# A change to a kernel

A Trainium2 kernel in raw Bass. Each change is traced through the code before it is run; then its result is given, and at the end why.

## The inputs

From the reference program:

~~~python
D_MODEL = 1024
BATCH = 1
SEQ = 512
DEPTH = 1
CHUNK = 64
EPS = 1e-6
GMLP_BLOCK = 128
GMLP_GROUPS = 4
GMLP_GROUP_DIM = 128
GMLP_WIDTH = GMLP_GROUPS * GMLP_GROUP_DIM
HG_HEADS = 8
HG_DK = 128
HG_DV = D_MODEL // HG_HEADS
HG_WIDTH = HG_HEADS * HG_DK
HG_VWIDTH = HG_HEADS * HG_DV
N_BRANCH = 2
D_FF = 4 * D_MODEL
IN_SPLITS = (GMLP_WIDTH, GMLP_WIDTH, HG_WIDTH, HG_WIDTH, HG_VWIDTH, HG_VWIDTH, D_MODEL, D_MODEL)
IN_COLS = sum(IN_SPLITS)
DEPTH_2 = 2
N_A = DEPTH_2 // 2
N_B = DEPTH_2 - N_A
N_HEADS = 16
HEAD_DIM = D_MODEL // N_HEADS
CONV_W = 3
D_FF_2 = 2816
Q_BLOCK = 128
_drawn_inputs = setup_inputs
def setup_inputs(seed=0):
    out = dict(first_inputs(seed))
    for name, value in second_inputs(seed + 1).items():
        if name != "x":
            out[name + "_2"] = value
    return out
def setup_inputs(seed=0):
    import zlib
    import numpy as np
    out = dict(_drawn_inputs(seed))
    spreads = {}
    factors = {'gmlp_ln_g': 3.265,
     'gmlp_ln_b': 8.0,
     'gmlp_bs': 2.757,
     'hg_norm_g': 2.942,
     'attn_norm_2': 3.383,
     'ffn_norm_2': 5.384,
     'kv_norm_2': 28.985,
     'k_norm_2': 31.997,
     'q_norm_2': 27.439}
    for name, (base, spread) in spreads.items():
        noise = np.random.default_rng([zlib.crc32(name.encode()), seed]).standard_normal(out[name].shape)
        drawn = base * np.exp(spread * noise) if base else spread * noise
        out[name] = __import__('jax').numpy.asarray(drawn.astype(out[name].dtype))
    for name, factor in factors.items():
        out[name] = (out[name] * factor).astype(out[name].dtype)
    return out
~~~

## The kernel

This version passes the check below. Parts that the changes do not touch are left out, as marked.

~~~python
from contextlib import ExitStack, contextmanager
import numpy as np
import concourse.bass as bass
from concourse import mybir
P = 128
SEQ = 512
D = 1024
DT = D // P
GROUPS = 4
HEADS_H = 8
D_FF1 = 4 * D
FF1_CHUNKS = D_FF1 // D
D_FF2 = 2816
FF2_TILES = D_FF2 // P
FF2_CHUNKS = (8, 8, 6)
HEADS_A = 16
HEAD_DIM = 64
EPS = 1e-6
BLK = SEQ // P
HALVES = (64, 32, 16, 8, 4, 2, 1)
LEVELS = len(HALVES)
NEG = -1e30
EXP_AND_LOG = 6
ARENA = 17328
RING = 3
FEED = 2
FILL = {0: [("zu", i) for i in range(4)], 8: [("gb", 6), ("gb", 7), ("upa", 0), ("upa", 1), ("upa", 2)]}
# ... lines 28 to 31 left out
ORDER = [("zv", i) for i in range(4)]
# ... lines 33 to 40 left out
AT = {key: i for i, key in enumerate(ORDER)}
START = {name: i for (name, n), i in AT.items() if n == 0}
N_PANELS = len(ORDER)
LEVEL_GROUPS = ((0, 1), (2, 3), (4, 5), (6,))
GROUPS_L = len(LEVEL_GROUPS)
CONST_COLS, LATE_COLS, PARAM_COLS = {}, {}, {}
# ... lines 47 to 51 left out
N_CONST = _at
LATE = _at = CONST_COLS["reset"][0]
# ... lines 54 to 56 left out
N_LATE = _at - LATE
# ... lines 58 to 64 left out
N_PARAM = _at
# ... lines 66 to 70 left out
    def __init__(self, eng, sem):
        self.eng, self.sem, self.n = eng, sem, 0
    def done(self, ins):
        ins.then_inc(self.sem, 1)
        self.n += 1
        return ins
    def wait(self):
        self.eng.wait_ge(self.sem, self.n)
def build(nc, xT, panels, const, late, param, rows, ws, outT):
    F, R, BF = mybir.dt.float32, mybir.dt.float32r, mybir.dt.bfloat16
    ALU, AX = mybir.AluOpType, mybir.AxisListType
    ACT = mybir.ActivationFunctionType
    ctx = ExitStack()
    with ctx:
        def sb(name, shape, dt=F):
            return ctx.enter_context(nc.sbuf_tensor(name, shape, dt))
        def sem(name):
            return ctx.enter_context(nc.semaphore(name))
# ... lines 89 to 96 left out
        A, B = (a_hi, a_lo), (b_hi, b_lo)
# ... lines 98 to 104 left out
        def c(name):
            a, n = (CONST_COLS if name in CONST_COLS else LATE_COLS)[name]
            return consts[:, a:a + n]
        def gain(name, i=0):
            a, _ = PARAM_COLS[name]
            return params[:, a + i:a + i + 1]
        used = [0]
        def take(*shape):
            n = int(np.prod(shape))
            a = used[0]
            used[0] += n
            assert used[0] <= ARENA, used[0]
            v = arena[:, a:a + n]
            if len(shape) == 2:
                v = v.rearrange("p (a n) -> p a n", a=shape[0])
            return v
# ... lines 121 to 131 left out
        used[0] = after_ln
        qk = take(2 + LEVELS, SEQ)
        first_sq = qk[:, 0:DT, :]
        z, za, g, cum, cum_r = take(SEQ), take(SEQ), take(SEQ), take(SEQ), take(SEQ)
        q, k, vT, silu_o = take(SEQ), take(SEQ), take(SEQ), take(2, SEQ)
        z_o = take(SEQ)
        v_nat, k_nat, scores = take(BLK, P), take(BLK - 1, P), take(BLK, P)
        state = k_nat
        chunk_decay = take(BLK)
# ... lines 141 to 158 left out
        OFF_P = [0, 128, 384, 768]
        OFF_T = [0, 5 * P, 8 * P, 4 * P]
# ... lines 161 to 168 left out
        ps = ctx.enter_context(nc.psum_tensor("ps", [P, 8, SEQ], F))
# ... lines 170 to 210 left out
        def bank_of(p):
            return p if p < GROUPS else p % 2
        def even(buf):
            return buf.rearrange("p (j c n) -> p j c n", j=BLK // 2, c=2)[:, :, 0, :]
        def odd(buf):
            return buf.rearrange("p (j c n) -> p j c n", j=BLK // 2, c=2)[:, :, 1, :]
        def odd_back(buf):
            return buf.rearrange("p (j c n) -> p j c n", j=BLK // 2, c=2)[:, :, 1, ::-1]
        def halves_of(buf):
            return [buf[:, i * SEQ // 2:(i + 1) * SEQ // 2].rearrange("p (j n) -> p j n", j=BLK // 2) for i in (0, 1)]
        block = ctx.enter_context(nc.Block())
        S = START
        SCORES = {(0, 3): (2, 0), (0, 2): (3, 0), (0, 0): (3, 384), (0, 1): (4, 0),
                  (1, 3): (5, 0), (1, 2): (6, 0), (1, 0): (6, 384), (1, 1): (7, 0)}
        SCORE_ORDER = [(side, b) for b in (3, 2, 0, 1) for side in (0, 1)]
        SOFTMAX_ORDER = [(side, b) for side in (0, 1) for b in (3, 2, 0, 1)]
        SCORES_BEFORE = (1, 5, 5, 7, 7, 7, 7, 8)
        MAXIMA_BEFORE = (1, 3, 3, 4, 5, 7, 7, 8)
        TURNED = [(2, [(0, 0, 0)]), (3, [(0, 3, 0), (0, 1, P)]), (5, [(1, 0, 0)]), (6, [(1, 3, 0), (1, 1, P)]),
                  (7, [(0, 2, 0), (1, 2, 2 * P)])]
        def half_of(side):
            return slice(side * HEAD_DIM, (side + 1) * HEAD_DIM)
        @block.sync
        def _(sp):
            def load(p):
                if p >= RING:
                    sp.wait_ge(w_low, p - RING + 1)
                sp.dma_start(w_raw[:, p % RING, :], panels[p]).then_inc(w_in[p % RING], 16)
# ... lines 239 to 261 left out
        def _(pool):
            def low(p):
                if p >= N_PANELS:
                    return
                pool.wait_ge(w_high, p + 1)
                if p >= RING:
                    pool.wait_ge(made, p - RING + 1)
                nc.gpsimd.tensor_tensor(w_lo[:, p % RING, :], w_raw[:, p % RING, :], w_hi[:, p % RING, :].bitcast(F),
                                        ALU.subtract).then_inc(w_low, 1)
            for p in range(N_PANELS):
                low(p)
        @block.scalar
        def _(act):
            steps = Steps(act, act_steps)
            def high(p):
                if p >= N_PANELS:
                    return
                act.wait_ge(w_in[p % RING], 16 * (p // RING + 1))
                if p >= RING:
                    act.wait_ge(made, p - RING + 1)
                nc.scalar.copy(w_hi[:, p % RING, :], w_raw[:, p % RING, :]).then_inc(w_high, 1)
            def split(dst, src, scale=None):
                return nc.scalar.activation(dst, src, ACT.Copy, scale=1.0 if scale is None else scale)
            def load_exp_and_log():
                act.add_instruction(mybir.InstLoadActFuncSet(
                    name=nc.get_next_instruction_name(), act_func_set_id=EXP_AND_LOG, ins=[], outs=[]))
            def root(r, src, inv_n, dst):
                act.wait_ge(sums_ready, r + 1)
                nc.scalar.activation(dst, src, ACT.Ln, bias=c("eps"), scale=inv_n).then_inc(sums_read, 1)
                act.wait_ge(sums_read, r + 1)
                nc.scalar.activation(dst, dst, ACT.Exp, scale=-0.5).then_inc(root_ready, 1)
            def stream_root(r):
                load_exp_and_log()
                root(r, ps[:, 7, :], 1.0 / D, inv_rms[:, :])
            def log_sigmoid_part(dst, src, done):
                steps.done(nc.scalar.activation(dst, src, ACT.Abs))
                steps.wait()
                steps.done(nc.scalar.activation(dst, dst, ACT.Exp, scale=-1.0))
                steps.wait()
                nc.scalar.activation(dst, dst, ACT.Ln, bias=1.0).then_inc(done, 1)
            def square_x(s, m):
                if s > 0 or m >= 2:
                    act.wait_ge(summed, 8 * s + m - 1)
                nc.scalar.activation(squares[:, m % 2, :], x[:, m, :], ACT.Square).then_inc(squared, 1)
            def split_x(m, name, to):
                split(to[0][:, m, :], x[:, m, :], gain(name, m)).then_inc(x_high, 1)
            load_exp_and_log()
            act.wait_ge(param_in, 16)
# ... lines 310 to 318 left out
            def gelu(t, panel):
                act.wait_ge(evicted, AT[panel] + 1)
                nc.scalar.activation(t, t, ACT.Gelu).then_inc(gelu_done, 1)
# ... lines 322 to 328 left out
            def norm_gmlp():
                act.wait_ge(ln_var, BLK)
                steps.done(nc.scalar.activation(ln_root[:, :], ln_mv[:, :, 1], ACT.Ln, bias=c("eps")))
                steps.wait()
                nc.scalar.activation(ln_inv[:, :], ln_root[:, :], ACT.Exp, scale=-0.5).then_inc(ln_rooted, 1)
            def split_gmlp(groups):
                for gr in groups:
                    act.wait_ge(y_a, gr + 1)
                    split(gm_hi[:, gr, :], zu[:, gr, :]).then_inc(gm_high, 1)
            def head(h, a):
# ... lines 339 to 373 left out
                if h is not None:
                    act.wait_ge(q_arg, h + 1)
                    nc.scalar.activation(za[:, :], za[:, :], ACT.Exp).then_inc(q_sig, 1)
                    act.wait_ge(spans_done, h * 3 + 1)
                    nc.scalar.activation(qk[:, 0, :], qk[:, 0, :], ACT.Exp).then_inc(decays_done, 1)
                high(p + 5)
                if h in (3, 4):
                    split_gmlp((0, 1) if h == 3 else (2, 3))
                if h is not None:
                    act.wait_ge(spans_done, h * 3 + 2)
                    nc.scalar.activation(qk[:, 2:6, :], qk[:, 2:6, :], ACT.Exp).then_inc(decays_done, 1)
                if a is not None:
                    act.wait_ge(o_made, a + 1)
                    nc.scalar.activation(o_sq[:, :], ps[:, 7, :], ACT.Square).then_inc(o_squared, 1)
                if h is not None:
                    act.wait_ge(spans_done, h * 3 + 3)
                    nc.scalar.activation(qk[:, 6:, :], qk[:, 6:, :], ACT.Exp).then_inc(decays_done, 1)
                    nc.scalar.activation(qk[:, 1, :], cum[:, :], ACT.Exp)
                    nc.scalar.activation(chunk_decay[:, :], cum[:, P - 1:SEQ:P], ACT.Exp).then_inc(decays_done, 1)
                fill = FILL[h] if h is not None else FILL[HEADS_H][4:]
# ... lines 394 to 416 left out
            for m in range(DT):
# ... lines 418 to 420 left out
                split(a_hi[:, m, :], y[:, m, :]).then_inc(hid_high, 1)
            def residual(p0, s, name, to):
                for m in range(DT):
                    high(p0 + m + FEED)
                    act.wait_ge(evicted, p0 + m + 1)
                    square_x(s, m)
                    split_x(m, name, to)
            residual(S["out1"], S_FFN, "norm_ffn", B)
            def ff1_up(ch):
                p0 = S["ff1"] + 16 * ch
                for m in range(DT):
                    high(p0 + m + FEED)
                    if ch == 0 and m == 0:
                        stream_root(R_FFN)
                    act.wait_ge(hid_raw, 8 * ch + (m + 1))
                    split(a_hi[:, m, :], relu_sq[:, m % 2, :]).then_inc(hid_high, 1)
# ... lines 437 to 493 left out
            def root_k(m):
                if m > 0:
                    act.wait_ge(k_normed, m)
                root(R_K + m, ps[:, 7, :], 1.0 / HEAD_DIM, k_inv[:, :])
            act.wait_ge(late_in, 16)
            split(halves_r, c("halves")).then_inc(halves_made, 1)
# ... lines 500 to 523 left out
            def forget_rows():
                act.wait_ge(log_done, 1)
                split(forget, log_c).then_inc(forget_high, 1)
            def softmax(a):
                for (side, b), before in zip(SOFTMAX_ORDER, MAXIMA_BEFORE):
                    bk, at = SCORES[side, b]
                    act.wait_ge(maxed, a * 2 * BLK + before)
                    nc.scalar.activation(prob[side][:, OFF_P[b]:OFF_P[b] + P * (b + 1)], ps[:, bk, at:at + P * (b + 1)],
                                         ACT.Exp, bias=row_neg[:, side * BLK + b:side * BLK + b + 1],
                                         accum_out=row_sum[:, side * BLK + b:side * BLK + b + 1]).then_inc(exped, 1)
            def copy_prob(a):
                for side in range(2):
                    act.wait_ge(turned_p, a * len(TURNED) + 2 * side + 1)
                    nc.scalar.copy(prob_t[:, side, 0:SEQ], ps[:, 5 if side else 2, :]).then_inc(copied_even, 1)
                act.wait_ge(turned_p, a * len(TURNED) + 5)
                nc.scalar.copy(prob_t[:, :, OFF_T[2]:], ps[:, 7, :].rearrange("p (s n) -> p s n", s=2)).then_inc(copied_even, 1)
            def pair(m, a):
                p = S["qg"] + 2 * m if m is not None else None
                if a is not None:
                    softmax(a)
                if m is not None:
# ... lines 545 to 549 left out
                    high(p + FEED + 1)
                    root(R_Q + m, ps[:, 4, :], 1.0 / HEAD_DIM, q_inv[:, :])
                if a is not None:
                    copy_prob(a)
# ... lines 554 to 563 left out
            for m in range(DT):
                pair(m, m - 1 if m > 0 else None)
            high(S["out3"] + FEED)
            pair(None, DT - 1)
            for m in range(DT):
                if m > 0:
# ... lines 570 to 575 left out
        def _(dve):
            v = nc.vector
            steps = Steps(dve, dve_steps)
            def link(ins):
                steps.done(ins)
                steps.wait()
            def bank(p):
                return ps[:, bank_of(p), :]
            def wait_made(p):
                dve.wait_ge(made, p + 1)
            def scale_out(dst, p):
                wait_made(p)
                return v.tensor_tensor(dst, bank(p), inv_rms[:, :], ALU.mult)
            def wait_root(r):
                dve.wait_ge(root_ready, r + 1)
            def sum_squares(s, m):
# ... lines 592 to 601 left out
                else:
                    dve.wait_ge(summed, 8 * s + m)
                    v.tensor_tensor(sum_sq[:, :], sum_sq[:, :], squares[:, m % 2, :], ALU.add).then_inc(summed, 1)
            def low_x(n, m, name, to):
                dve.wait_ge(x_high, 8 * n + m + 1)
                v.scalar_tensor_tensor(to[1][:, m, :], x[:, m, :], gain(name, m), to[0][:, m, :].bitcast(F),
                                       ALU.mult, ALU.subtract).then_inc(x_low, 1)
            def low_hid(count, m, src, to):
                dve.wait_ge(hid_high, count)
                v.tensor_tensor(to[1][:, m, :], src, to[0][:, m, :].bitcast(F),
                                ALU.subtract).then_inc(hid_low, 1)
            def residual(p0, s, n, name, to):
                for m in range(DT):
                    wait_made(p0 + m)
                    if s == S_FFN:
                        dve.wait_ge(x_again[m], 16)
                    v.tensor_tensor(x[:, m, :], x[:, m, :], bank(p0 + m), ALU.add).then_inc(evicted, 1)
                    if s is not None:
                        sum_squares(s, m)
                    low_x(n, m, name, to)
            v.memset(scores[:, :, :], 0.0).then_inc(scores_clear, 1)
            dve.wait_ge(param_in, 16)
            for m in range(DT):
# ... lines 625 to 633 left out
            def layer_norm(b):
                v.tensor_scalar(vn[:, b, :], ps[:, 2 + b, :], ln_mv[:, b, 0:1], ln_inv[:, b:b + 1],
                                ALU.subtract, ALU.mult).then_inc(v_normed, 1)
            def gmlp_bias():
                dve.wait_ge(ws_summed, 1)
                for gr in range(GROUPS):
                    at = slice(gr * P, (gr + 1) * P)
                    steps.done(v.scalar_tensor_tensor(mix_bias[:, at], ps[:, 7, at], gain("ln_b", gr), rows_sb[:, at],
                                                      ALU.mult, ALU.add))
                steps.wait()
            def gmlp_stats():
                for b in range(BLK):
                    dve.wait_ge(v_turned, b + 1)
                    link(v.bn_stats(ln_stats[:, b, :], ps[:, 2 + b, :]))
                    v.bn_aggr(ln_mv[:, b, :], ln_stats[:, b, :]).then_inc(ln_var, 1)
            def gmlp_out(gr):
                dve.wait_ge(mixed, gr + 1)
                bias = mix_bias[:, gr * P:(gr + 1) * P].unsqueeze(1).broadcast_to([P, BLK, P])
                v.scalar_tensor_tensor(zv[:, gr, :].rearrange("p (b n) -> p b n", b=BLK),
                                       ps[:, 2 + gr, :].rearrange("p (b n) -> p b n", b=BLK),
                                       gain("ln_g", gr), bias, ALU.mult, ALU.add).then_inc(mixed_read, 1)
            def gmlp_gate(gr):
                dve.wait_ge(mixed_read, gr + 1)
                dve.wait_ge(gelu_done, GROUPS + gr + 1)
                v.tensor_tensor(zu[:, gr, :], zu[:, gr, :], zv[:, gr, :], ALU.mult).then_inc(y_a, 1)
            def low_gmlp(gr):
                dve.wait_ge(gm_high, gr + 1)
                v.tensor_tensor(gm_lo[:, gr, :], zu[:, gr, :], gm_hi[:, gr, :].bitcast(F),
                                ALU.subtract).then_inc(gm_low, 1)
            def take_levels(gr, a):
# ... lines 664 to 666 left out
                masks = c("levels").bitcast(mybir.dt.uint8)
                for at, n in enumerate(LEVEL_GROUPS[gr]):
                    half = HALVES[n]
                    got = ps[:, 4 + gr % 2, at * 2 * P:(at + 1) * 2 * P]
                    if n == 0:
                        by_chunk = got.rearrange("p (j c n) -> p j c n", j=BLK // 2, c=2)
                        to = scores[:, :, half:P].rearrange("p (j c) n -> p j c n", c=2)
                        v.tensor_copy(to[0:half, :, 0, :], by_chunk[0:half, :, 0, :])
                        ins = v.tensor_copy(to[half:P, :, 1, :], by_chunk[half:P, :, 1, :])
                    else:
                        dst = scores[:, :, :].rearrange("p b (s t h) -> p b s t h", t=2, h=half)[:, :, :, 1, :]
                        ins = v.copy_predicated(
                            dst, masks[:, n * P:(n + 1) * P].unsqueeze(1).broadcast_to([P, BLK // 2, P]),
                            got.rearrange("p (b s h) -> p b s h", b=BLK, h=half))
                    link(ins)
                if gr == 1:
                    dve.wait_ge(diag_made, a + 1)
                    link(v.copy_predicated(
                        scores[:, :, :],
                        c("diagonal").bitcast(mybir.dt.uint8).unsqueeze(1).broadcast_to([P, BLK // 2, 2 * P]),
                        ps[:, 6, :].rearrange("p (b n) -> p b n", b=BLK)))
                v.engine_nop().then_inc(level_taken, 1)
            def states(a):
                dve.wait_ge(kv_made, a + 1)
                link(v.tensor_copy(state[:, 0, :], ps[:, 3, 0:P]))
                for n in range(1, BLK - 1):
                    ins = v.scalar_tensor_tensor(state[:, n, :], state[:, n - 1, :], chunk_decay[:, n:n + 1],
                                                 ps[:, 3, n * P:(n + 1) * P], ALU.mult, ALU.add)
                    if n < BLK - 2:
                        link(ins)
                ins.then_inc(states_done, 1)
            cum_k = g
            def key_order(buf, first, across, half, column=1):
                steps = [[across, 2], [2 * half, SEQ // (4 * half)], [column, half]]
                return bass.AP(buf.tensor, buf.offset + first, [buf.ap[0]] + steps)
            def turn_back():
                for i, part in enumerate((even, odd_back)):
                    v.tensor_copy(halves_of(cum_r)[i], part(cum))
                    ins = v.tensor_tensor(halves_of(cum_k)[i], part(cum), part(za), ALU.subtract)
                ins.then_inc(cum_keyed, 1)
            def span(n):
                if n == 0:
                    last = bass.AP(cum_r.tensor, cum_r.offset + P - 1, [cum_r.ap[0], [P + 1, 2], [P, 2], [0, P]])
                    return v.tensor_tensor(qk[:, 0, :].rearrange("p (c j n) -> p c j n", c=2, j=2), last,
                                           cum_k.rearrange("p (c j n) -> p c j n", c=2, j=2), ALU.subtract)
                half = HALVES[n - 1]
                lv = qk[:, 1 + n, :]
                cu = cum[:, :].rearrange("p (b s h) -> p b s h", s=2, h=half)
                v.tensor_tensor(key_order(lv, 0, half, half), key_order(cum_r, half - 1, SEQ // 2 + 1, half, 0),
# ... lines 716 to 719 left out
            def decay_queries(tiles):
                for n in tiles:
                    half = HALVES[n - 1]
                    lv = qk[:, 1 + n, SEQ // 2:SEQ].rearrange("p (s h) -> p s h", h=half)
                    qv = q[:, :].rearrange("p (b s h) -> p b s h", s=2, h=half)[:, :, 1, :]
                    v.tensor_tensor(lv, lv, qv, ALU.mult).then_inc(queries_decayed, 1)
            def fill_out(p):
                name, m = ORDER[p]
                if name == "upa":
                    wait_made(p)
                    dve.wait_ge(gate_a, m + 1)
                    v.tensor_tensor(y[:, m, :], y[:, m, :], bank(p), ALU.mult).then_inc(evicted, 1)
                else:
                    scale_out({"zu": zu, "ga": y, "gb": gb}[name][:, m, :], p).then_inc(evicted, 1)
            def head(h, a):
# ... lines 735 to 819 left out
                if h is not None:
                    dve.wait_ge(decays_done, h * 4 + 4)
                    v.tensor_tensor(qk[:, 1, :], qk[:, 1, :], q[:, :], ALU.mult).then_inc(queries_decayed, 1)
                else:
                    fill_out(p + 3)
# ... lines 825 to 853 left out
            def ff1_up(ch):
                p0 = S["ff1"] + 16 * ch
                for m in range(DT):
                    if ch == 0 and m == 0:
                        wait_root(R_FFN)
                    scale_out(relu[:, m % 2, :], p0 + m).then_inc(evicted, 1)
                    dve.wait_ge(evicted, p0 + (m + 1))
                    v.scalar_tensor_tensor(relu_sq[:, m % 2, :], relu[:, m % 2, :], 0.0, relu[:, m % 2, :],
                                           ALU.max, ALU.mult).then_inc(hid_raw, 1)
                    low_hid(8 * ch + (HID_FF1 + m + 1), m, relu_sq[:, m % 2, :], A)
# ... lines 864 to 893 left out
            def convolve(dst, src, taps):
                link(v.tensor_scalar(dst, src[:, 2:SEQ + 2], taps[2], None, ALU.mult))
                link(v.scalar_tensor_tensor(dst, src[:, 1:SEQ + 1], taps[1], dst, ALU.mult, ALU.add))
                return v.scalar_tensor_tensor(dst, src[:, 0:SEQ], taps[0], dst, ALU.mult, ALU.add)
# ... lines 898 to 918 left out
                        convolve(conv_u[:, j, :], padded[:, j, :],
                                 [gain(f"conv_{l}", m + (t * FF2_TILES + t0)) for t in range(3)]).then_inc(conv_done, 1)
                        scale_out(conv_t[:, j, :], p + 1).then_inc(evicted, 1)
                        dve.wait_ge(evicted, p + 2)
                        dve.wait_ge(silu_done, m + (l * FF2_TILES + t0 + 1))
                        v.tensor_tensor(conv_o[:, j, :], conv_u[:, j, :], conv_t[:, j, :],
                                        ALU.mult).then_inc(hid_raw, 1)
                        low_hid(m + (hid0 + t0 + 1), m, conv_o[:, j, :], B if l else A)
                    p0 += 2 * size
                    t0 += size
                    last = n == len(FF2_CHUNKS) - 1
                    if last and l == 0:
                        residual(p0, S_ATTN1, X_KV, "kv", B)
                    else:
                        for m in range(DT):
                            wait_made(p0 + m)
                            v.tensor_tensor(x[:, m, :], x[:, m, :], bank(p0 + m), ALU.add).then_inc(evicted, 1)
                    p0 += DT
            ffn(0)
            wait_root(R_ATTN1)
            def low_sq(n, src):
                dve.wait_ge(sq_high, n + 1)
                v.tensor_tensor(sq_lo, src, sq_hi.bitcast(F), ALU.subtract).then_inc(sq_low, 1)
            def norm_k(m):
                wait_root(R_K + m)
                v.scalar_tensor_tensor(k_all[:, m, :], k_raw[:, m % 2, :], gain("k_norm"), k_inv[:, :],
                                       ALU.mult, ALU.mult).then_inc(k_normed, 1)
            for m in range(DT):
                if m >= 2:
                    dve.wait_ge(k_normed, m - 1)
                scale_out(k_raw[:, m % 2, :], S["k"] + m).then_inc(evicted, 1)
                if m > 0:
                    norm_k(m - 1)
                low_sq(m, k_sq[:, m % 2, :])
            for m in range(DT):
                if m >= 2:
                    dve.wait_ge(v_spread, m - 1)
                scale_out(v_raw[:, m % 2, :], S["v"] + m).then_inc(evicted, 1)
                if m == 0:
                    norm_k(DT - 1)
                if m > 0:
                    low_x(X_Q, m - 1, "attn_1", A)
            low_x(X_Q, DT - 1, "attn_1", A)
            p = S["f"]
            wait_made(p)
            v.tensor_tensor(logit, bank(p), inv_rms[:, :], ALU.mult).then_inc(evicted, 1)
            dve.wait_ge(evicted, p + 1)
            link(v.tensor_scalar(logit, logit, gain("b_f"), None, ALU.add))
            v.scalar_tensor_tensor(logit_a, logit, -1.0, logit, ALU.mult, ALU.max).then_inc(l_abs, 1)
            v.tensor_scalar(q_gain[:, :], gain("q_norm"), HEAD_DIM ** -0.5, None, ALU.mult)
            dve.wait_ge(late_in, 16)
            v.tensor_copy(gm_lo[:, :, :].rearrange("p g (h n) -> p (g h) n", n=P),
                          c("onehot").unsqueeze(2).broadcast_to([P, HEADS_A, P]))
            dve.wait_ge(l_log, 1)
            link(v.scalar_tensor_tensor(logit, logit, 0.0, logit_a, ALU.min, ALU.subtract))
            v.tensor_tensor_scan(log_c, c("ones")[:, 0:1].broadcast_to([P, SEQ]), logit, 0.0,
                                 ALU.mult, ALU.add).then_inc(log_done, 1)
            def forget_rows():
                dve.wait_ge(forget_high, 1)
                dve.wait_ge(log_done, 1)
                for r in (slice(32, 64), slice(96, 128)):
                    ins = v.tensor_tensor(forget[r, :], log_c[r, :], forget[r, :].bitcast(F), ALU.subtract)
                ins.then_inc(forget_done, 1)
            def maxima(a):
                for (side, b), before in zip(SOFTMAX_ORDER, SCORES_BEFORE):
                    bk, at = SCORES[side, b]
                    dve.wait_ge(scored, a * 2 * BLK + before)
                    v.tensor_reduce(row_neg[:, side * BLK + b:side * BLK + b + 1], ps[:, bk, at:at + P * (b + 1)],
                                    AX.X, ALU.max, negate=True).then_inc(maxed, 1)
            def scale_prob(a, side):
                dve.wait_ge(exped, a * 2 * BLK + (side + 1) * BLK)
                of = slice(side * BLK, (side + 1) * BLK)
                link(v.reciprocal(row_inv[:, of], row_sum[:, of]))
                for b in range(BLK):
                    at = prob[side][:, OFF_P[b]:OFF_P[b] + P * (b + 1)]
                    v.tensor_scalar(at, at, row_inv[:, side * BLK + b:side * BLK + b + 1], None,
                                    ALU.mult).then_inc(scaled, 1)
            def copy_prob(a):
                for side in range(2):
                    dve.wait_ge(turned_p, a * len(TURNED) + 2 * side + 2)
                    v.tensor_copy(prob_t[:, side, SEQ:2 * SEQ], ps[:, 6 if side else 3, :]).then_inc(copied_odd, 1)
            def pair(m, a):
                p = S["qg"] + 2 * m if m is not None else None
                if a is not None:
                    maxima(a)
                    if a > 0:
                        low_hid(a + HID_ATTN, a - 1, o_all[:, :], B)
                    scale_prob(a, 0)
                if m is not None:
                    scale_out(q_raw[:, :], p).then_inc(evicted, 1)
                if a is not None:
                    scale_prob(a, 1)
                if m is not None:
                    low_sq(DT + m, q_sq[:, :])
                if a is not None:
                    copy_prob(a)
                if m is not None:
                    wait_root(R_Q + m)
                    v.scalar_tensor_tensor(q_n[:, :], q_raw[:, :], q_gain[:, :], q_inv[:, :],
                                           ALU.mult, ALU.mult).then_inc(q_normed, 1)
                    if m == 0:
                        forget_rows()
                    scale_out(gate[:, m % 2, :], p + 1).then_inc(evicted, 1)
                if a is not None:
                    dve.wait_ge(gate_done, a + 1)
                    dve.wait_ge(attended, a + 1)
                    v.tensor_tensor(o_all[:, :], ps[:, 4, :], gate[:, a % 2, :], ALU.mult).then_inc(attn_read, 1)
                if m is not None:
                    dve.wait_ge(gate_log, m + 1)
                    v.scalar_tensor_tensor(gate_l[:, :], gate[:, m % 2, :], 0.0, gate_l[:, :], ALU.min,
                                           ALU.subtract).then_inc(gate_arg, 1)
                if m is None:
                    low_hid(a + (HID_ATTN + 1), a, o_all[:, :], B)
            for m in range(DT):
                pair(m, m - 1 if m > 0 else None)
            pair(None, DT - 1)
            residual(S["out3"], S_FFN1, X_FFN1, "ffn_1", A)
            ffn(1)
        @block.tensor
        def _(pe):
            def product(p, hi, lo, tiles=DT, ready=None, done=None, part=None):
                j = p % RING
                part = part or (0, tiles)
                if part[0] == 0:
                    pe.wait_ge(w_low, p + 1)
                    if p >= GROUPS:
                        pe.wait_ge(evicted, p - 1)
                for kt in range(*part):
                    if ready is not None:
                        pe.wait_ge(ready, done + (kt + 1))
                    wh, wl = w_hi[:, j, kt * P:(kt + 1) * P], w_lo[:, j, kt * P:(kt + 1) * P]
                    o = ps[:, bank_of(p), :]
                    nc.tensor.matmul(o, wh, hi[:, kt, :], start=(kt == 0), stop=False)
                    nc.tensor.matmul(o, wh, lo[:, kt, :], start=False, stop=False)
                    ins = nc.tensor.matmul(o, wl, hi[:, kt, :], start=False, stop=(kt == tiles - 1))
                if part[1] == tiles:
                    ins.then_inc(made, 1)
            def sums(bank_n, weights, src):
                nc.tensor.matmul(ps[:, bank_n, :], weights, src, start=True, stop=True).then_inc(sums_ready, 1)
            def stream_sums(s):
                if s == S_MIX:
                    pe.wait_ge(c_in, 16)
                pe.wait_ge(summed, 8 * s + 8)
                sums(7, c("ones"), sum_sq[:, :])
            def linear(p0, n, hi, lo, ready, done, tiles=DT, stream=None):
                for m in range(n):
                    product(p0 + m, hi, lo, tiles, ready if m == 0 else None, done)
                    if m == 0 and stream is not None:
                        stream_sums(stream)
            def first_pair():
                def part(p, kt, w, src, start=False, stop=False):
                    return nc.tensor.matmul(ps[:, p, :], w[:, p, kt * P:(kt + 1) * P], src[:, kt, :],
                                            start=start, stop=stop)
                for kt in range(DT + 2):
                    if kt < DT:
                        pe.wait_ge(x_high, kt + 1)
                        for p in range(2):
                            pe.wait_ge(w_high, p + 1)
                            part(p, kt, w_hi, a_hi, start=(kt == 0))
                    if kt >= 2:
                        pe.wait_ge(x_low, kt - 1)
                        for p in range(2):
                            part(p, kt - 2, w_hi, a_lo)
                for p in range(2):
                    pe.wait_ge(w_low, p + 1)
                    for kt in range(DT):
                        ins = part(p, kt, w_lo, a_hi, stop=(kt == DT - 1))
                    ins.then_inc(made, 1)
            pe.wait_ge(scores_clear, 1)
            for n in range(5):
                nc.tensor.matmul(ps[:, 7, :], scores[:, 0, :], scores[:, :, :], start=True, stop=True)
            first_pair()
            product(2, a_hi, a_lo)
            stream_sums(S_MIX)
            product(3, a_hi, a_lo)
            def turn_zv(b):
                pe.wait_ge(gelu_done, GROUPS)
                for gr in range(GROUPS):
                    ins = nc.tensor.transpose(ps[:, 2 + b, gr * P:(gr + 1) * P],
                                              zv[:, gr, b * P:(b + 1) * P], c("ident"))
                ins.then_inc(v_turned, 1)
            def mix():
                pe.wait_ge(v_normed, BLK)
                for gr in range(GROUPS):
                    for b in range(BLK):
                        ins = nc.tensor.matmul(ps[:, 2 + gr, b * P:(b + 1) * P], vn[:, b, gr * P:(gr + 1) * P],
                                               ws_sb[:, gr, :], start=True, stop=True)
                    ins.then_inc(mixed, 1)
            def turns(a):
                pe.wait_ge(evicted, AT["heads", 4 * a + 2] + 1)
                if a > 0:
                    pe.wait_ge(sums_read, a + (R_HEAD))
                else:
                    pe.wait_ge(mixed_read, GROUPS)
                for b in range(BLK):
                    ins = nc.tensor.transpose(ps[:, 2, b * P:(b + 1) * P], vT[:, b * P:(b + 1) * P], c("ident"))
                ins.then_inc(turned_v, 1)
                pe.wait_ge(decays_done, a * 4 + 1)
                if a > 0:
                    pe.wait_ge(states_done, a)
                for b in range(BLK - 1):
                    ins = nc.tensor.transpose(ps[:, 3, b * P:(b + 1) * P],
                                              qk[:, 0, (b % 2 * 2 + b // 2) * P:(b % 2 * 2 + b // 2 + 1) * P], c("ident"))
                ins.then_inc(turned_k, 1)
                pe.wait_ge(q_done, a + 1)
                pe.wait_ge(k_done, a + 1)
                if a > 0:
                    pe.wait_ge(level_taken, a * GROUPS_L)
                for b in range(BLK):
                    at = slice(b * P, (b + 1) * P)
                    ins = nc.tensor.matmul(ps[:, 6, at], k[:, at], q[:, at], start=True, stop=True)
                ins.then_inc(diag_made, 1)
            def levels(gr, a):
                if gr == 0:
                    pe.wait_ge(decays_done, a * 4 + 3)
                    pe.wait_ge(queries_decayed, a * (LEVELS + 1) + LEVELS)
                if gr >= 2 or a > 0:
                    pe.wait_ge(level_taken, a * GROUPS_L + (gr - 1))
                for at, n in enumerate(LEVEL_GROUPS[gr]):
                    for j in range(BLK // 2):
                        pair = slice(j * P, (j + 1) * P)
                        to = at * 2 * P + j * P
                        ins = nc.tensor.matmul(ps[:, 4 + gr % 2, to:to + P], qk[:, 2 + n, 0:SEQ // 2][:, pair],
                                               qk[:, 2 + n, SEQ // 2:SEQ][:, pair], start=True, stop=True)
                ins.then_inc(level_made, 1)
            def chunk_kv(a):
                pe.wait_ge(copied_v, a + 1)
                pe.wait_ge(copied_k, a + 1)
                for b in range(BLK - 1):
                    ins = nc.tensor.matmul(ps[:, 3, b * P:(b + 1) * P], k_nat[:, b, :], v_nat[:, b, :],
                                           start=True, stop=True)
                ins.then_inc(kv_made, 1)
            def outputs(a):
                if a > 0:
                    pe.wait_ge(y_b, a)
                pe.wait_ge(states_done, a + 1)
                pe.wait_ge(queries_decayed, a * (LEVELS + 1) + (LEVELS + 1))
                pe.wait_ge(level_taken, a * GROUPS_L + GROUPS_L)
                for b in range(BLK):
                    at = slice(b * P, (b + 1) * P)
                    ins = nc.tensor.matmul(ps[:, 7, at], v_nat[:, b, :], scores[:, b, :], start=True, stop=(b == 0))
                    if b > 0:
                        ins = nc.tensor.matmul(ps[:, 7, at], state[:, b - 1, :], qk[:, 1, at], start=False, stop=True)
                ins.then_inc(o_made, 1)
            def output_sums(a):
                pe.wait_ge(o_squared, a + 1)
                sums(2, c("ones"), o_sq[:, :])
            def up_a(m):
                product(S["upa"] + m, gm_hi, gm_lo, GROUPS, gm_low if m == 0 else None, 0)
            def head(h, a):
                p = AT["heads", 4 * h]
                product(p, a_hi, a_lo)
                if h == 0:
                    for b in range(BLK):
                        turn_zv(b)
                    pe.wait_ge(ws_masked, 1)
                    nc.tensor.matmul(ps[:, 7, :], c("ones"), ws_sb[:, :, :], start=True, stop=True).then_inc(ws_summed, 1)
                if a is not None:
                    turns(a)
                    levels(0, a)
                product(p + 1, a_hi, a_lo, part=(0, 4))
                if a is not None:
                    levels(1, a)
                product(p + 1, a_hi, a_lo, part=(4, DT))
                if a is not None:
                    chunk_kv(a)
                    levels(2, a)
                product(p + 2, a_hi, a_lo, part=(0, 4))
                if a is not None:
                    levels(3, a)
                product(p + 2, a_hi, a_lo, part=(4, DT))
                product(p + 3, a_hi, a_lo, part=(0, 4))
                if a is not None:
                    outputs(a)
                product(p + 3, a_hi, a_lo, part=(4, DT))
                product(p + 4, a_hi, a_lo)
                if a is not None:
                    output_sums(a)
                for e in range(1, len(FILL[h])):
                    product(p + 4 + e, a_hi, a_lo)
                    if h == 0 and e == 1:
                        mix()
            def last_head(a):
                p = AT["gb", 6]
                product(p, a_hi, a_lo)
                turns(a)
                levels(0, a)
                product(p + 1, a_hi, a_lo, part=(0, 4))
                levels(1, a)
                product(p + 1, a_hi, a_lo, part=(4, DT))
                chunk_kv(a)
                levels(2, a)
                up_a(0)
                levels(3, a)
                up_a(1)
                outputs(a)
                up_a(2)
                output_sums(a)
                for m in range(3, DT):
                    up_a(m)
            for h in range(HEADS_H):
                head(h, h - 1 if h > 0 else None)
            last_head(HEADS_H - 1)
            linear(S["upb"], DT, b_hi, b_lo, hid_low, HID_HEADS)
            linear(S["out1"], DT, a_hi, a_lo, hid_low, HID_MIX)
            for ch in range(FF1_CHUNKS):
                p0 = S["ff1"] + 16 * ch
                linear(p0, DT, b_hi, b_lo, x_low if ch == 0 else None, 8 * X_FFN, stream=S_FFN if ch == 0 else None)
                linear(p0 + 8, DT, a_hi, a_lo, hid_low, 8 * ch + HID_FF1)
            for m in range(DT):
                product(S["conv_b"] + m, b_hi, b_lo, DT, x_low if m == 0 else None, 8 * X_ATTN0)
                if m == 0:
                    pe.wait_ge(final_sum, 2 * DT)
                    sums(7, c("ones"), sum_sq[:, :])
                    sums(6, c("ones"), sum_sq_2[:, :])
            linear(S["conv_ch"], 2 * DT, b_hi, b_lo, None, None)
            linear(S["out2"], DT, a_hi, a_lo, hid_low, HID_CONV)
            def ffn(l):
                p0, t0 = S[f"ffn_{l}"], 0
                norm, hid = (A, B) if l else (B, A)
                for n, size in enumerate(FF2_CHUNKS):
                    linear(p0, 2 * size, *norm, x_low if n == 0 else None, 8 * (X_FFN1 if l else X_FFN0),
                           stream=(S_FFN1 if l else S_FFN0) if n == 0 else None)
                    p0 += 2 * size
                    linear(p0, DT, *hid, hid_low, (HID_FFN1 if l else HID_FFN0) + t0, tiles=size)
                    p0 += DT
                    t0 += size
            ffn(0)
            pe.wait_ge(late_in, 16)
            def square_sums(bank_n, n):
                pe.wait_ge(halves_made, 1)
                pe.wait_ge(sq_low, n + 1)
                nc.tensor.matmul(ps[:, bank_n, :], halves_r, sq_hi, start=True, stop=False)
                nc.tensor.matmul(ps[:, bank_n, :], halves_r, sq_lo, start=False, stop=True).then_inc(sums_ready, 1)
            def k_sums(m):
                pe.wait_ge(sums_read, R_K + m)
                square_sums(7, m)
            def spread_v(m):
                pe.wait_ge(evicted, S["v"] + m + 1)
                if m >= 2:
                    pe.wait_ge(v_copied, m - 1)
                for b in range(BLK):
                    ins = nc.tensor.transpose(ps[:, 2 + m % 2, b * P:(b + 1) * P],
                                              v_raw[:, m % 2, b * P:(b + 1) * P], c("ident"))
                ins.then_inc(v_spread, 1)
            for m in range(DT):
                product(S["k"] + m, b_hi, b_lo, DT, x_low if m == 0 else None, 8 * X_KV)
                if m == 0:
                    stream_sums(S_ATTN1)
                if m > 0:
                    k_sums(m - 1)
            for m in range(DT):
                product(S["v"] + m, b_hi, b_lo)
                if m == 0:
                    k_sums(DT - 1)
                if m > 0:
                    spread_v(m - 1)
            product(S["f"], b_hi, b_lo)
            spread_v(DT - 1)
            mask_q, mask_k = c("mask_q").bitcast(BF), c("mask_k").bitcast(BF)
            pe.wait_ge(k_normed, DT)
            pe.wait_ge(v_copied, DT)
            def score_heads(a):
                pe.wait_ge(q_normed, a + 1)
                for b in (3, 2, 0, 1):
                    if a > 0 and b == 1:
                        pe.wait_ge(attn_read, a)
                    for side in range(2):
                        bk, at = SCORES[side, b]
                        nc.tensor.matmul(ps[:, bk, at:at + P * (b + 1)], q_n[half_of(side), b * P:(b + 1) * P],
                                         k_all[half_of(side), a, 0:P * (b + 1)], start=True, stop=False)
                    for side in range(2):
                        bk, at = SCORES[side, b]
                        hot = (2 * a + side) * P
                        nc.tensor.matmul(ps[:, bk, at:at + P * (b + 1)],
                                         gm_lo[half_of(side), hot // SEQ, hot % SEQ:hot % SEQ + P],
                                         forget[half_of(side), 0:P * (b + 1)], start=False, stop=False)
                    for n in range(2):
                        part = slice((1 - n) * HEAD_DIM, (1 - n) * HEAD_DIM + P)
                        for side in range(2):
                            bk, at = SCORES[side, b]
                            ins = nc.tensor.matmul(ps[:, bk, at + b * P:at + (b + 1) * P], mask_q[half_of(side), part],
                                                   mask_k[half_of(side), part], start=False, stop=(n == 1))
                            if n == 1:
                                ins.then_inc(scored, 1)
            def turn_prob(a, side):
                pe.wait_ge(scaled, a * 2 * BLK + (side + 1) * BLK)
                for bk, parts in TURNED[2:] if side else TURNED[:2]:
                    for side, b, at in parts:
                        for qb in range(b, BLK):
                            off, to = OFF_P[qb] + b * P, at + (qb - b) * P
                            ins = nc.tensor.transpose(ps[:, bk, to:to + P], prob[side][:, off:off + P], c("ident"))
                    ins.then_inc(turned_p, 1)
            def attend(a):
                pe.wait_ge(copied_even, a * 3 + 3)
                pe.wait_ge(copied_odd, a * 2 + 2)
                for b in range(BLK):
                    for side in range(2):
                        f = b * P + side * HEAD_DIM
                        ins = nc.tensor.matmul(ps[half_of(side), 4, b * P:SEQ], v_all[:, a, f:f + HEAD_DIM],
                                               prob_t[:, side, OFF_T[b]:OFF_T[b] + SEQ - P * b],
                                               start=(b == 0), stop=(b == BLK - 1))
                ins.then_inc(attended, 1)
            def pair(m, a):
                p = S["qg"] + 2 * m if m is not None else None
                if a is not None:
# ... lines 1325 to 1342 left out
                if a is not None:
                    if m is not None:
                        pe.wait_ge(sums_read, m + (R_Q + 1))
                    attend(a)
            pair(0, None)
            pe.wait_ge(forget_done, 1)
            for m in range(1, DT):
                pair(m, m - 1)
            pair(None, DT - 1)
            product(S["out3"], b_hi, b_lo, DT, hid_low, HID_ATTN, part=(7, DT))
            product(S["out3"] + 1, b_hi, b_lo, part=(7, DT))
            linear(S["out3"] + 2, DT - 2, b_hi, b_lo, None, None)
            ffn(1)
def constants():
    t = np.arange(P)
    levels = np.zeros((P, LEVELS, 2, P // 2), np.uint8)
    for n, half in enumerate(HALVES):
        later = t[t % (2 * half) >= half]
        same = t[:, None] // (2 * half) == later[None, :] // (2 * half)
        levels[:, n, 0] = same & (t[:, None] % (2 * half) < half)
        levels[:, n, 1] = levels[::-1, n, 0]
    diagonal = np.stack([np.eye(P), np.eye(P)[::-1]], axis=1).astype(np.uint8)
    reset = np.tile((np.arange(SEQ) % P != 0).astype(np.float32), (P, 1))
    def packed(a):
        return np.ascontiguousarray(a.reshape(P, -1)).view(np.float32)
    def bf16(a):
        return packed((np.ascontiguousarray(a, np.float32).view(np.uint32) >> 16).astype(np.uint16))
    band = np.arange(3 * HEAD_DIM)[None, :] - HEAD_DIM - t[:, None] % HEAD_DIM
    parts = {"ident": np.eye(P), "ones": np.ones((P, P)), "eps": np.full((P, 1), EPS), "reset": reset,
             "levels": packed(levels), "diagonal": packed(diagonal)}
    late = {"halves": (t[:, None] // HEAD_DIM == t[None, :] // HEAD_DIM),
            "mask_q": bf16(band == 0), "mask_k": bf16(np.where(band > 0, NEG, 0.0)),
            "onehot": -np.tile(np.eye(P // 4)[:, :HEADS_A], (4, 1))}
    return [np.concatenate([np.asarray(of[n], np.float32) for n in names], axis=1)
            for of, names in ((parts, CONST_COLS), (late, LATE_COLS))]
def by_panel(w):
    rows, cols = w.shape
    out = np.zeros((cols // P, P, DT, P), w.dtype)
    out[:, :, :rows // P] = w.reshape(rows // P, P, cols // P, P).transpose(2, 1, 0, 3)
    return out.reshape(cols // P, P, D)
def lay_out(i):
    w_in = i["w_in"][0]
# ... lines 1385 to 1394 left out
    def ffn(l):
        a, gg = (by_panel(w) for w in np.split(i["ffn_w_up_2"][l], 2, axis=1))
        out, t = [], 0
        for size in FF2_CHUNKS:
            out.append(np.stack([a[t:t + size], gg[t:t + size]], axis=1).reshape(-1, P, D))
            out.append(by_panel(i["ffn_w_down_2"][l][t * P:(t + size) * P]))
            t += size
        return np.concatenate(out)
# ... lines 1403 to 1415 left out
    panels = np.stack([stacks[name][n] for name, n in ORDER])
    def cols(a):
        return a.reshape(-1, P).T
    parts = {"norm_mix": cols(i["norm_mix"][0]), "norm_ffn": cols(i["norm_ffn"][0]),
             "final_norm": cols(i["final_norm"]), "attn_0": cols(i["attn_norm_2"][0]),
             "attn_1": cols(i["attn_norm_2"][1]), "ffn_0": cols(i["ffn_norm_2"][0]),
             "ffn_1": cols(i["ffn_norm_2"][1]), "kv": cols(i["kv_norm_2"]),
             "hg_norm": i["hg_norm_g"][0][:, None], "k_norm": np.tile(i["k_norm_2"], 2)[:, None],
             "q_norm": np.tile(i["q_norm_2"][0], 2)[:, None], "b_f": b_f,
             "ln_g": cols(i["gmlp_ln_g"][0]), "ln_b": cols(i["gmlp_ln_b"][0]),
             "a_conv": cols(i["a_conv_2"][0].reshape(-1)), "conv_0": cols(i["ffn_conv_2"][0].reshape(-1)),
             "conv_1": cols(i["ffn_conv_2"][1].reshape(-1))}
    param = np.concatenate([parts[n] for n in PARAM_COLS], axis=1)
    rows = i["gmlp_bs"][0].reshape(-1)
# ... lines 1430 to 1433 left out
def kernel(**inputs):
# ... lines 1435 to 1438 left out
    for name, a in lay_out({n: np.asarray(a) for n, a in inputs.items()}).items():
        a = np.ascontiguousarray(a)
        arrays[f"in_{name}"] = a
        args.append(nc.dram_tensor(f"in_{name}", a.shape, mybir.dt.from_np(a.dtype), kind="ExternalInput").ap())
    out = nc.dram_tensor("outT", (DT, P, SEQ), mybir.dt.float32, kind="ExternalOutput").ap()
# ... lines 1444 to 1447 left out
~~~

## The check

Each version is built for the chip and then run in the instruction-level simulator with its race detector on. The run must end, and the outputs must be finite and agree with the reference within bounds. A version can fail by a data race, a semaphore race, a deadlock, NaN or inf, wrong values, a read of memory that it has not written, or a refusal by the build. The simulator fills memory that was never written with NaN and refuses most reads of bytes that still belong to an earlier tile. The race detector takes semaphore waits and drains, with what follows from them, as order. Queue order serves between TensorE's matmuls and transposes, except in the row-tile case below; on another engine it does not order a compute instruction's write after an earlier compute instruction's read, whatever the distance. It also counts as data races, when nothing orders them, two engines on one PSUM bank and 32-partition quadrant, reads included; two matmuls from different row tiles of one tiling mode into one bank and quadrant; and two Pool instructions in which different Q7 cores both read or both write the same 16 partitions, the cores being counted from each operand's start partition. A wait on an engine's compute instruction covers its earlier compute instructions. Most reads of SBUF or PSUM bytes last written under another tensor's name are refused, padding included.

## Change 1, to the kernel above

~~~diff
--- before.py
+++ after.py
@@ -1086,7 +1086,7 @@
                     ins.then_inc(made, 1)
             pe.wait_ge(scores_clear, 1)
             for n in range(5):
-                nc.tensor.matmul(ps[:, 7, :], scores[:, 0, :], scores[:, :, :], start=True, stop=True)
+                nc.tensor.matmul(ps[:, 6 if n == 0 else 7, :], scores[:, 0, :], scores[:, :, :], start=True, stop=True)
             first_pair()
             product(2, a_hi, a_lo)
             stream_sums(S_MIX)
@@ -1125,9 +1125,17 @@
                 if a > 0:
                     pe.wait_ge(level_taken, a * GROUPS_L)
                 for b in range(BLK):
-                    at = slice(b * P, (b + 1) * P)
-                    ins = nc.tensor.matmul(ps[:, 6, at], k[:, at], q[:, at], start=True, stop=True)
+                    for s in range(2):
+                        keys = slice(b * P + s * HEAD_DIM, b * P + (s + 1) * HEAD_DIM)
+                        to = b * P + (s if b % 2 == 0 else 1 - s) * HEAD_DIM
+                        at = slice(to, to + HEAD_DIM)
+                        ins = nc.tensor.matmul(ps[half_of(s), 6, at], k[:, keys], q[:, at], start=True, stop=True)
                 ins.then_inc(diag_made, 1)
+            def later_of(cols, n, s):
+                if n == 0:
+                    return cols[:, s * HEAD_DIM:(s + 1) * HEAD_DIM]
+                quarters = cols.rearrange("p (c n) -> p c n", c=4)
+                return quarters[:, 1:3, :] if s else quarters[:, 0:4:3, :]
             def levels(gr, a):
                 if gr == 0:
                     pe.wait_ge(decays_done, a * 4 + 3)
@@ -1136,10 +1144,12 @@
                     pe.wait_ge(level_taken, a * GROUPS_L + (gr - 1))
                 for at, n in enumerate(LEVEL_GROUPS[gr]):
                     for j in range(BLK // 2):
-                        pair = slice(j * P, (j + 1) * P)
                         to = at * 2 * P + j * P
-                        ins = nc.tensor.matmul(ps[:, 4 + gr % 2, to:to + P], qk[:, 2 + n, 0:SEQ // 2][:, pair],
-                                               qk[:, 2 + n, SEQ // 2:SEQ][:, pair], start=True, stop=True)
+                        for s in range(2):
+                            keys = qk[:, 2 + n, j * P + s * HEAD_DIM:j * P + (s + 1) * HEAD_DIM]
+                            later = later_of(qk[:, 2 + n, SEQ // 2 + j * P:SEQ // 2 + (j + 1) * P], n, s)
+                            ins = nc.tensor.matmul(later_of(ps[half_of(s), 4 + gr % 2, to:to + P], n, s), keys, later,
+                                                   start=True, stop=True)
                 ins.then_inc(level_made, 1)
             def chunk_kv(a):
                 pe.wait_ge(copied_v, a + 1)
~~~

### Trace

1. The hunks in order.
- Hunk 1: warm-up matmul n = 0 writes all of bank 6 instead of bank 7; n = 1..4 stay on bank 7. It reads `scores` after `scores_clear`.
- Hunk 2: the diagonal matmuls in `turns` become 8 matmuls of 64 keys by 64 queries into `ps[half_of(s), 6, at]`, with `diag_made` on the last.
- Hunk 3: new helper `later_of`, giving a 64-column slice or a two-quarter view.
- Hunk 4: the matmuls in `levels` split by s into `ps[half_of(s), 4 + gr % 2, ...]`, with `level_made` on the last.

2. Semaphores. No wait is removed. `diag_made` and `level_made` still rise by one per call, attached to the last matmul. The Trainium skill, "TensorE: Matmul & The Clock Gate", states that matmuls start and end in program order, so that increment covers the earlier halves. The counts `diag_made, a + 1` and `level_taken` are unchanged.

3. Tiling. Each new stationary operand has 128 partitions and 64 columns, so every matmul is one row tile from partition 0. Outputs start at partition 0 or 64, which are column tiles on disjoint quadrants. The race rule concerns different row tiles and is not triggered. `ps[half_of(s), ...]` starts at a legal column position. Every matmul has `start=True, stop=True`: clearing bits leaves data in place and nothing accumulates. The moving view `[128, 2, 32]` and the output view `[64, 2, 32]` match at 64 elements, with steps inside one partition and one bank.

4. Hunk 1. The TensorE queue orders the warm-up before all later bank 6 matmuls. Readers of bank 6 wait on `diag_made` or later counts, which cover it. Bank 6 holds zeros afterwards, since `scores` was set by `v.memset(scores[:, :, :], 0.0)`. Bank 7 keeps four full writes.

5. Diagonal values. The mask is `np.stack([np.eye(P), np.eye(P)[::-1]], axis=1)`, broadcast over pairs of blocks: even b takes column = row, odd b takes column = 127 − row.
- b = 0, s = 0: rows 0..63, columns 0..63. s = 1: rows 64..127, columns 64..127. The diagonal is covered.
- b = 1, s = 0: `to` = 128 + 64, rows 0..63 need local columns 127..64, covered. s = 1: `to` = 128, rows 64..127 need columns 63..0, covered.
- b = 3, s = 0: keys 384..447, `to` = 448; s = 1: keys 448..511, `to` = 384.
Key columns and query columns are sub-blocks of the old product, so each selected element has its old value.

6. Diagonal reads. `copy_predicated` reads all of `ps[:, 6, :]`. Are the skipped quarter blocks written? Hunk 1 writes the whole bank first, so this closes.

7. Level n = 0, bank 4, `at` = 0, columns 0..255. For j = 0, s = 0 writes partitions 0..63 at columns 0..63, and s = 1 writes partitions 64..127 at columns 64..127; j = 1 repeats at 128. The reader takes `by_chunk[0:half, :, 0, :]` and `by_chunk[half:P, :, 1, :]` with chunks of 64 columns: exactly these regions, and nothing else.

8. Levels n ≥ 1, values. Per j the 128 columns are c = 0, 1 of 64 later queries each, matching `masks[:, n * P:(n + 1) * P]`. For n = 1, half = 32: `later` is 32..63 (index 0..31) and 96..127 (index 32..63). For c = 0, rows 0..31 select index 0..31 and rows 64..95 select index 32..63. For c = 1 the rows are reversed: rows 96..127 select index 0..31, rows 32..63 select index 32..63. So s = 0 needs quarters 0 and 3, which is `quarters[:, 0:4:3, :]`, and s = 1 needs quarters 1 and 2, which is `quarters[:, 1:3, :]`. For n = 3 (half 8) and n = 6 (half 1), later indices 0..31 still lie below position 64, so the same split holds. Selected values are unchanged.

9. Levels n ≥ 1, reads. `copy_predicated` names the whole `got = ps[:, 4 + gr % 2, at * 2 * P:(at + 1) * 2 * P]` on 128 partitions, while `levels` now writes half of it. At a = 0: gr = 0 reads bank 4 columns 256..511; gr = 1 reads bank 5 columns 0..511; gr = 2 reads all of bank 4; gr = 3 reads bank 5 columns 0..255. Who wrote the skipped parts earlier?

10. Earlier writers of banks 4 and 5. `head(0, None)` runs before `head(1, 0)`. With h = 0, `turn_zv(b)` for b = 0..3 transposes into `ps[:, 2 + b, gr * P:(gr + 1) * P]` for gr = 0..3: banks 2, 3, 4, 5, each 512 columns on 128 partitions. `FILL[0]` has four entries, so e = 1 occurs and `mix()` writes `ps[:, 2 + gr, b * P:(b + 1) * P]`, again banks 2..5 in full. All are under the name `ps`. The skipped parts hold finite values that the masks discard, so no unwritten byte is read.

11. Write after read on banks 4, 5, 6. At a = 0, `turns` waits `mixed_read, GROUPS` before `levels(0, 0)`; that covers the VectorE reads of banks 2..5 in `gmlp_out`. The `gmlp_bias` read is on bank 7. For a > 0, `pe.wait_ge(level_taken, a * GROUPS_L)` precedes the diagonal: 4 at a = 1, 28 at a = 7. In `levels`, the wait is `a * 4 + gr − 1`: gr = 2, a = 0 waits 1 (bank 4 taken); gr = 0, a = 1 waits 3 (gr = 2 of a = 0 taken); gr = 3, a = 7 waits 30 (gr = 1 of a = 7 taken). Each reader is linked before `level_taken` rises.

12. Read after write. The wait on `level_made` in `take_levels` is among the lines left out. The number of increments per group stays one, after all writes of the group. The new matmuls read subsets of the `k`, `q` and `qk` ranges under the waits `q_done`, `k_done`, `decays_done` and `queries_decayed`.

13. Later users. The convolution sums write `ps[:, 6, :]` whole through `sums(6, ...)`. The attention scores open each region with `start=True`, so leftover written-bits from the narrower matmuls do not enter. No buffer grows.

14. Weighing. No race, count error or wrong selection was found. The riskiest new access is the full-width `copy_predicated` read of banks 4, 5 and 6 over regions the halved matmuls skip; it is closed by `mix()` and `turn_zv` for banks 4 and 5 and by `ps[:, 6 if n == 0 else 7, :]` for bank 6. The remaining risk is the strided PSUM output `quarters[:, 0:4:3, :]` at the build, whose runs are 32 contiguous fp32 columns in one bank. The version is expected to pass.

Verdict before the run: it passes the check (chance of passing: 88 in 100).

### Result

The version passed the check. It also gave the right result on a Trainium2 chip.

## Why change 1 passed

A near version read memory that it had not written, or went out of bounds:

~~~text
RuntimeError: Attempt to read data for psum tensor ps (id: 1) accessed memory that's partially uninitialized
~~~

From that version to this one:

~~~diff
--- before.py
+++ after.py
@@ -1087,5 +1087,5 @@
             pe.wait_ge(scores_clear, 1)
             for n in range(5):
-                nc.tensor.matmul(ps[:, 7, :], scores[:, 0, :], scores[:, :, :], start=True, stop=True)
+                nc.tensor.matmul(ps[:, 6 if n == 0 else 7, :], scores[:, 0, :], scores[:, :, :], start=True, stop=True)
             first_pair()
             product(2, a_hi, a_lo)
~~~

The halved diagonal matmuls write `ps[half_of(s), 6, at]`: 64 partitions by 64 columns, two of the four quarters of each 128-column block. The reader in `take_levels` still names all of `ps[:, 6, :]` in `copy_predicated`. The deciding rule comes from the message: a read of PSUM whose range is only partly written is refused, whatever the mask selects. Before the change, the four full matmuls into `ps[:, 6, at]` covered the bank themselves.

The near version kept all five warm-up matmuls on bank 7 and stopped with "accessed memory that's partially uninitialized" on `ps`. The message names no instruction. The read is likely the bank 6 `copy_predicated` at a = 0, since the only difference is `ps[:, 6 if n == 0 else 7, :]`, which fills bank 6 with zeros on 128 partitions by 512 columns. TensorE program order and `diag_made` place that write before the read.

Banks 4 and 5 have the same gaps after the split in `levels`, but `turn_zv` and `mix()` write banks 2 to 5 whole in `head(0, None)`. The masks discard the skipped parts, and `later_of` keeps the selected ones. The near version on a chip: not run; the `diagonal` mask selects none of the skipped elements.

The trace in hindsight. The forecast was right. Step 6 decided it: "Hunk 1 writes the whole bank first", the very line whose absence failed the near version; steps 9 and 10 closed the same risk for banks 4 and 5. The waits of step 11 recount as 4, 28, 1, 3 and 30. Step 12 rested on the left-out `level_made` wait in `take_levels`, and the pass agrees with it; step 10 rests on printed lines, the four entries of `FILL[0]` and the calls of `turn_zv` and `mix()` in the TensorE `head`. The result settles the doubt of step 14: the strided output `quarters[:, 0:4:3, :]` builds, and the chip run gave the right values.

To carry over. When matmuls are narrowed to write only part of a PSUM bank that a masked `copy_predicated` still reads whole, find for each such bank an earlier write that covers the skipped partitions and columns before the first read.
